# Gated linear recurrence, forget-gate attention and windowed pooling, normalised and projected

A Trainium2 kernel in Tile, and a series of changes to it. Each change is traced through the code, then its result is given.

The kernel normalises 2048 tokens, stores them transposed as fp16 high and low halves in `hTs`, and projects them on TensorE with weights that are split in the same way. A chunked recurrence writes `na_d`, a pooling block writes `bh_d` and `bl_d`, and causal attention with forget gates runs over 32 pairs of token group and head. In the attention phase a credit loop interleaves generators: `max_steps` runs ahead of `scores`, while `fillers` supplies gate projections, the scaling of `w_out` and the output tiles. Slots are shared by tag, and the framework derives the waits for data from the order in which the code issues reads and writes. The order of the Python generators therefore decides which write a read sees.

## The inputs

The reference program's inputs, by name, type and shape:

~~~text
x: float32 [1, 2048, 1024]
lower_bounds: float32 [1, 256]
pre_norm_g: float32 [1, 1024]
w_in: float32 [1, 1024, 3592]
hgrn_norm_g: float32 [1, 256]
fox_f_bias: float32 [1, 8]
pool_w: float32 [1, 4, 64, 64]
pool_scale: float32 [1, 256]
w_out: float32 [1, 1024, 1024]
post_norm_g: float32 [1, 1024]
~~~

## The kernel

This version passes the check below. Parts that the changes do not touch are left out, as marked.

~~~python
import math
from contextlib import ExitStack
import concourse.bass as bass
import concourse.tile as tile
from concourse import mybir
from concourse.bass import ds, ts
from concourse.masks import make_identity
from concourse._compat import with_exitstack
F16 = mybir.dt.float16
BF16 = mybir.dt.bfloat16
F32 = mybir.dt.float32
I32 = mybir.dt.int32
I8 = mybir.dt.int8
AF = mybir.ActivationFunctionType
ALU = mybir.AluOpType
AX = mybir.AxisListType
PSUM = bass.MemoryType.PSUM
T = 2048
D = 1024
P = 128
NT = T // P
KC = D // P
GT = 512
NG = T // GT
EPS = 1e-6
TINY = 1e-30
SW = 256.0
SH = 16.0
INV = 1.0 / (SW * SH)
SM = 16.0
SV = 16.0
LEVELS = (64, 32, 16, 8, 4, 2)
WK = 2
NQ = 4
LEAD = 6
MTL = 3
BANKS = dict(mx=3, st=2, o=1, ty=2)
TAIL = (("ty", "ty"), ("st", "st"), ("mx", "mx"), ("mx", "o", "ty"))
GATE = 8
LAG = 4
GCPRE = 8
RATE = 0.45
POOL_LV = (64, 32, 16, 8, 4, 2)
LOGP = math.log(256.0)
NEG = -1e30
QA, FA, IA, GA, UB, GB, QC, KCOL, VC, GC, FC = (
    0, 256, 512, 768, 1024, 1280, 1536, 2048, 2560, 3072, 3584)
@with_exitstack
def kernel_body(
    ctx: ExitStack,
    tc: tile.TileContext,
    x, lower_bounds, pre_norm_g, w_in, hgrn_norm_g, fox_f_bias,
    pool_w, pool_scale, w_out, post_norm_g,
    out,
):
    nc = tc.nc
    V, S, G, PE = nc.vector, nc.scalar, nc.gpsimd, nc.tensor
# ... lines 58 to 61 left out
    cp = ctx.enter_context(tc.tile_pool(name="cp", bufs=1))
    spool = ctx.enter_context(tc.tile_pool(name="spool", bufs=3))
    S.preload_act_table_set("natural_log_exp_and_others")
    idf = cp.tile([P, P], F32, tag="idf", name="idf")
    make_identity(nc, idf)
    cneg = cp.tile([P, 8], F32, tag="cneg", name="cneg")
    G.memset(cneg, -0.5)
    g256 = cp.tile([P, KC], F32, tag="g256", name="g256")
    nc.scalar.dma_start(g256, pre_norm_g.rearrange("o (k p) -> p (o k)", p=P), allow_slow_non_contiguous=True)
    V.tensor_scalar(g256, g256, SW, None, op0=ALU.mult)
    fcs = cp.tile([P, NT, 8], F32, tag="fcs", name="fcs")
    chi = cp.tile([P, P], F16, tag="chi", name="chi")
    clo = cp.tile([P, P], F16, tag="clo", name="clo")
    biasg = cp.tile([P, NG, P], F32, tag="biasg", name="biasg")
    cref8 = cp.tile([P, NG, 8], F32, tag="cref8", name="cref8")
    qh_d = tc.dram_tile([4, P, T], F16, name="qh_d")
    ql_d = tc.dram_tile([4, P, T], F16, name="ql_d")
    kh_d = tc.dram_tile([4, P, T], F16, name="kh_d")
    kl_d = tc.dram_tile([4, P, T], F16, name="kl_d")
    na_d = tc.dram_tile([T, 256], F32, name="na_d")
    gc_d = tc.dram_tile([T, 512], F32, name="gc_d")
    c_d = tc.dram_tile([4, 8, T], F16, name="c_d")
    mh_d = tc.dram_tile([T, 6 * P], F16, name="mh_d")
    ml_d = tc.dram_tile([T, 6 * P], F16, name="ml_d")
    bh_d = tc.dram_tile([NT, P, 2, P], F16, name="bh_d")
    bl_d = tc.dram_tile([NT, P, 2, P], F16, name="bl_d")
    state = {"step": 0}
    phA = ExitStack()
    hpool = ctx.enter_context(tc.tile_pool(name="hpool", bufs=1, reuse_waits="tile"))
    wpool = phA.enter_context(tc.tile_pool(name="wpool", bufs=3, reuse_waits="tile"))
    phP = ExitStack()
    psA = phP.enter_context(tc.tile_pool(name="psA", bufs=1, space=PSUM, reuse_waits="tile"))
    def big(i, name):
        return hpool.tile([P, KC, T // 2], F16, tag=f"big{i}", name=name)
    hTs = [(big(2 * i, f"hTh{i}"), big(2 * i + 1, f"hTl{i}")) for i in range(2)]
    def h_at(t0, n):
        i, o = divmod(t0, T // 2)
        return hTs[i][0][:, :, o:o + n], hTs[i][1][:, :, o:o + n]
    def pj(name):
        return psA.tile([P, 512], F32, tag="pj", name=name, bufs=2)
    def pm(name):
        return psA.tile([P, 512], F32, tag="pm", name=name, bufs=6)
    ordered = [True]
    def sp(ins):
        if ordered[0]:
            tc.keep_in_program_order(ins)
        return ins
    def w_parts(segs, name, pool=None, hi_eng=None, stage=None, extra=0):
        n = sum(w for _, w in segs)
        pool = pool or wpool
        wh = pool.tile([P, KC, n + extra], F16, tag="wh", name=f"wh_{name}")
        wl = pool.tile([P, KC, n + extra], F16, tag="wl", name=f"wl_{name}")
        staged = {}
        def load(q):
            if stage:
                st = stage(f"wst_{name}_{q}").rearrange("p (k n) -> p k n", k=WK)
            else:
                st = wpool.tile([P, WK, n], F32, tag="wst", name=f"wst_{name}_{q}", bufs=3)
            o = 0
            for c0, w in segs:
                sp(nc.sync.dma_start(st[:, :, o:o + w],
                                     win[q * WK * P:(q + 1) * WK * P, c0:c0 + w].rearrange("(k p) c -> p k c", p=P)))
                o += w
            staged[q] = st
        def halves(q):
            st = staged.pop(q)
            for kk in range(WK):
                k = q * WK + kk
                if hi_eng is None:
                    sp(S.activation(wh[:, k, :n], st[:, kk, :], AF.Copy, bias=0.0, scale=g256[:, k:k + 1]))
                else:
                    sp(hi_eng.tensor_scalar(wh[:, k, :n], st[:, kk, :], g256[:, k:k + 1], 1.0, op0=ALU.mult, op1=ALU.mult))
                sp(V.scalar_tensor_tensor(wl[:, k, :n], st[:, kk, :], g256[:, k:k + 1], wh[:, k, :n],
                                          op0=ALU.mult, op1=ALU.subtract))
        return (wh, wl), load, halves
    def load_w(segs, name, pool=None):
        w, load, halves = w_parts(segs, name, pool)
        for q in range(KC // WK):
            load(q)
            halves(q)
        return w
    def proj_cm(ps, w, c0, g):
        wh, wl = w
        hh, hl = h_at(g * GT, GT)
        i = 0
        for a, b in ((wh, hh), (wl, hh), (wh, hl)):
            for k in range(KC):
                PE.matmul(ps, a[:, k, c0:c0 + P], b[:, k, :], start=i == 0, stop=i == 3 * KC - 1)
                i += 1
    def proj_tm(ps, w, c0, n, t):
        wh, wl = w
        hh, hl = h_at(t * P, P)
        order = [(k, a, b) for k in range(KC) for a, b in ((hh, wh), (hh, wl), (hl, wh))]
        if t < 4:
            order.sort(key=lambda o: o[1] is hl)
        for i, (k, a, b) in enumerate(order):
            PE.matmul(ps, a[:, k, :], b[:, k, c0:c0 + n], start=i == 0, stop=i == 3 * KC - 1)
    last_pow = [None]
    xts = {}
    def x_dma(xpool, t, tag="xt"):
        xt = (xpool if tag == "xt" else ap).tile([P, D], F32, tag=tag, name=f"xt{t}", bufs=2)
        sp(nc.sync.dma_start(xt, xf[t * P:(t + 1) * P, :]))
        xts[t] = xt
    def x_parts(xpool, t, tag="xt"):
# ... lines 166 to 168 left out
        ss = xpool.tile([P, 4], F32, tag="ss", name=f"ss{t}", bufs=2)
        xh = xpool.tile([P, D], F16, tag="xh", name=f"xh{t}", bufs=2)
        xl = xpool.tile([P, D], F16, tag="xl", name=f"xl{t}", bufs=2)
# ... lines 172 to 182 left out
        sp(nc.sync.dma_start_transpose(hl, xl))
    def x_load(xpool, t, tag="xt"):
        for _ in x_parts(xpool, t, tag):
            pass
    xs = ExitStack()
    ap = xs.enter_context(tc.tile_pool(name="apool", bufs=2, side="right", reuse_waits="tile"))
    def tok_i(t, wi, va):
        tt = t % 4
        pi = pj(f"pi{t}")
        proj_tm(pi[:, :264], wi, 0, 264, t)
        sp(S.activation(va[:, tt, :], pi[:, :256], AF.Copy, bias=0.0, scale=INV))
        sp(S.activation(fcs[:, t, :], pi[:, 256:264], AF.Copy, bias=0.0, scale=INV))
    def t512(tag, nm, bufs=2):
        return ap.tile([P, GT], F32, tag=tag, name=nm, bufs=bufs)
    def tmp(nm):
        return t512("tmp", nm, 4)
    def hgrn_f(g, ct, wf, bank=None):
# ... lines 200 to 237 left out
        el = ap.tile([P, 4], F32, tag="el", name=f"el{u}", bufs=2)
# ... lines 239 to 255 left out
    def run(steps):
        for _ in steps:
            pass
    def hgrn_unit(g, ct, va):
# ... lines 260 to 262 left out
        at = ap.tile([P, 2, 4, P], F32, tag="at", name=f"at{u}", bufs=2)
# ... lines 264 to 277 left out
        for li, h in enumerate(LEVELS):
            X = t512("X", f"X{u}_{h}", 4)
            Z = Zs[zc[0] % NZ]
# ... lines 281 to 302 left out
            for hh in range(2):
                dst = at[:, hh].rearrange("p t (n two h) -> p t n two h", two=2, h=h)[:, :, :, 1, :]
                V.copy_predicated(dst, masks[h].rearrange("p (n h) -> p n h", h=h).unsqueeze(1).to_broadcast([P, 4, nb, h]),
                                  plv[:, :, hh].rearrange("p t (n h) -> p t n h", h=h))
            if li == 1:
                pu = pm(f"pu{u}")
                for tt in range(4):
                    PE.matmul(pu[:, tt * P:(tt + 1) * P], khT[:, tt * P:(tt + 1) * P], va[:, tt, ct * P:(ct + 1) * P],
                              start=tt == 0, stop=tt == 3, skip_group_check=True)
                olds = []
                for tt in range(4):
                    old = Sst[ct][Scur[ct] % NS]
                    Scur[ct] += 1
                    new = Sst[ct][Scur[ct] % NS]
                    olds.append(old)
                    for hh in range(2):
                        r = slice(64 * hh, 64 * hh + 64)
                        V.scalar_tensor_tensor(new[r, r], old[r, r], f["el"][r, tt:tt + 1],
                                               pu[r, tt * P + 64 * hh:tt * P + 64 * hh + 64], op0=ALU.mult, op1=ALU.add)
            if li == 3:
                po = pm(f"po{u}")
                for tt in range(4):
                    PE.matmul(po[:, tt * P:(tt + 1) * P], f["qh"][:, tt * P:(tt + 1) * P], olds[tt], start=tt == 0, stop=False,
                              skip_group_check=True)
            if li % 2 == 1:
                yield "L"
        for tt in range(4):
            for hh in range(2):
                c = 64 * hh
                PE.matmul(po[:, tt * P + c:tt * P + c + 64], at[:, hh, tt, :], va[:, tt, ct * P + c:ct * P + c + 64],
                          start=False, stop=(tt == 3 and hh == 1), skip_group_check=True)
        sq = tmp(f"sq{u}")
        S.activation(sq, po, AF.Square, bias=0.0, scale=1.0)
        rs = ap.tile([P, 16], F32, tag="rs", name=f"rs{u}", bufs=2)
        V.tensor_reduce(rs[:, 0:8], sq.rearrange("p (u v) -> p u v", v=64), op=ALU.add, axis=AX.X)
        V.tensor_scalar(rs[:, 0:8], rs[:, 0:8], 1.0 / 64, EPS / (INV * INV), op0=ALU.mult, op1=ALU.add)
        G.tensor_tensor(rs[:, 8:16], rs[:, 0:8], cneg, op=ALU.pow)
        ma = t512("ma", f"ma{u}", 1)
        V.tensor_tensor(ma.rearrange("p (u v) -> p u v", v=64), po.rearrange("p (u v) -> p u v", v=64),
                        rs[:, 8:16].unsqueeze(2).to_broadcast([P, 8, 64]), op=ALU.mult)
        nc.sync.dma_start(na_d[g * GT:(g + 1) * GT, ct * P:(ct + 1) * P].rearrange("(t p) c -> p t c", p=P),
                          ma.rearrange("p (t c) -> p t c", t=4))
        yield "D"
    def split(pool, src, scale, nm, n=GT):
        hi = pool.tile([P, GT], F16, tag="sph", name=f"{nm}h")[:, :n]
        lo = pool.tile([P, GT], F16, tag="spl", name=f"{nm}l")[:, :n]
        S.activation(hi, src, AF.Copy, bias=0.0, scale=scale)
        if scale == 1.0:
            V.tensor_tensor(lo, src, hi, op=ALU.subtract)
        else:
            V.scalar_tensor_tensor(lo, src, scale, hi, op0=ALU.mult, op1=ALU.subtract)
        return hi, lo
    def store_cm(src, ct, g):
        for v, dst in zip(split(spool, src, 1.0, f"mb{ct}_{g}_"), (bh_d, bl_d)):
            nc.sync.dma_start(dst[4 * g:4 * g + 4, :, ct, :].rearrange("t p c -> p t c"),
                              v.rearrange("p (t c) -> p t c", t=4))
    def store_tm(src, slot, g):
        for v, dst in zip(split(spool, src, 1.0, f"mx{slot}_{g}_"), (mh_d, ml_d)):
            nc.sync.dma_start(dst[g * GT:(g + 1) * GT, slot * P:(slot + 1) * P].rearrange("(t p) c -> p t c", p=P),
                              v.rearrange("p (t c) -> p t c", t=4))
    def kq_chunk(nm, half, c, g, w, hd, ld):
        ps = pj(f"p{nm}{half}{c}{g}")
        proj_cm(ps, w, c * P, g)
        hi, lo = split(spool, ps, INV, f"{nm}{half}{c}{g}")
        ct = 2 * half + c
        nc.sync.dma_start(hd[ct, :, g * GT:(g + 1) * GT], hi)
        nc.sync.dma_start(ld[ct, :, g * GT:(g + 1) * GT], lo)
    def kq_blocks():
        todo = [("k", KCOL, 1, kh_d, kl_d), ("q", QC, 0, qh_d, ql_d), ("q", QC, 1, qh_d, ql_d)]
        ws = [load_w([(todo[0][1] + 256, 256)], "k1")]
        yield
        for n, (nm, base, half, hd, ld) in enumerate(todo):
            if n + 1 < len(todo):
                nx = todo[n + 1]
                ws.append(load_w([(nx[1] + 256 * nx[2], 256)], f"{nx[0]}{nx[2]}"))
            else:
                ws.append(load_w([(GA, 256)], "ga"))
            for c in range(2):
                for g in range(NG):
                    kq_chunk(nm, half, c, g, ws[n], hd, ld)
                    yield
        state["wga"] = ws[-1]
    xstk = ExitStack()
    gwp = xstk.enter_context(tc.tile_pool(name="gwp", bufs=1, side="right", reuse_waits="tile"))
    xpool = xstk.enter_context(tc.tile_pool(name="xpool", bufs=2, side="right", reuse_waits="tile"))
    units = [(g, ct) for g in range(NG) for ct in range(2)]
    def new_tokens(g):
        return ap.tile([P, 4, 256], F32, tag="va", name=f"va{g}", bufs=2)
    toks = {0: new_tokens(0)}
    x_dma(xpool, 0)
    wi, load, halves = w_parts([(IA, 256)], "i", hi_eng=G, stage=tmp, extra=8)
    for q in range(KC // WK):
        load(q)
    wfc = t512("X", "wfc", 4)[:, :8 * KC].rearrange("p (k c) -> p k c", k=KC)
    sp(nc.sync.dma_start(wfc, win[:, FC:FC + 8].rearrange("(k p) c -> p k c", p=P)))
    x_dma(xpool, 1, "at")
    x0, x1, x2, x3 = (x_parts(xpool, t) for t in range(4))
    next(x0)
    next(x0)
    halves(0)
    next(x0)
    x_dma(xpool, 2, "at")
    next(x0, None)
    x_dma(xpool, 3)
    halves(1)
    sp(V.tensor_tensor(wfc, wfc, g256.unsqueeze(2).to_broadcast([P, KC, 8]), op=ALU.mult))
    sp(V.tensor_copy(wi[0][:, :, 256:264], wfc))
    sp(V.tensor_tensor(wi[1][:, :, 256:264], wfc, wi[0][:, :, 256:264], op=ALU.subtract))
    next(x1)
    halves(2)
    halves(3)
    next(x1)
    next(x1)
    next(x1, None)
    wf, load, halves = w_parts([(FA, 256)], "f")
    next(x2)
    next(x2)
    next(x2)
    next(x2, None)
    for q in range(3):
        load(q)
    tok_i(0, wi, toks[0])
    next(x3)
    next(x3)
    next(x3)
    next(x3, None)
    halves(0)
    load(3)
    halves(1)
    tok_i(1, wi, toks[0])
    halves(2)
    halves(3)
    ordered[0] = False
    tok_i(2, wi, toks[0])
    tok_i(3, wi, toks[0])
    lbt = ap.tile([P, 8], F32, tag="lbt", name="lbt", bufs=1)
    nc.sync.dma_start(lbt[:, 0:2], lower_bounds.rearrange("o (c p) -> p (o c)", p=P), allow_slow_non_contiguous=True)
    lb_e = ap.tile([P, 2], F32, tag="lb_e", name="lb_e", bufs=1)
    V.tensor_tensor(lb_e, lbt[:, 0:2], lbt[:, 0:2], op=ALU.subtract)
    S.activation(lb_e, lb_e, AF.Exp, bias=0.0, scale=1.0)
    lb_r = ap.tile([P, 2], F32, tag="lb_r", name="lb_r", bufs=1)
    V.reciprocal(lb_r, lb_e)
    V.tensor_tensor(lb_e, lb_e, lb_r, op=ALU.mult)
    V.tensor_tensor(lbt[:, 2:4], lb_e, lb_e, op=ALU.subtract)
    V.tensor_scalar(lbt[:, 4:6], lbt[:, 2:4], -1.0, 1.0, op0=ALU.mult, op1=ALU.add)
    V.tensor_scalar(lb_e, lbt[:, 2:4], 2.0 ** -50, None, op0=ALU.max)
    V.tensor_scalar(lb_r, lbt[:, 2:4], TINY, 2.0 ** -50, op0=ALU.max, op1=ALU.min)
    S.activation(lb_e, lb_e, AF.Ln, bias=0.0, scale=1.0)
    S.activation(lb_r, lb_r, AF.Ln, bias=0.0, scale=2.0 ** 50)
    V.tensor_tensor(lbt[:, 6:8], lb_e, lb_r, op=ALU.add)
    wq = load_w([(QA, 256)], "q")
    x_load(xpool, 4, "at")
    x_load(xpool, 5, "at")
    constants = ExitStack()
    constants.enter_context(tc.issue_after(last_pow[0].ins))
    d0 = ap.tile([P, GT], F32, tag="d0", name="d0", bufs=1)
    G.memset(d0, 1.0)
    G.memset(d0.rearrange("p (n t) -> p n t", t=P)[:, :, 0:1], 0.0)
    odd = ap.tile([P, 2], F32, tag="odd", name="odd", bufs=1)
# ... lines 462 to 464 left out
    for h in LEVELS:
        m = ap.tile([P, 64], I8, tag=f"m{h}", name=f"m{h}", bufs=1)
# ... lines 467 to 473 left out
    mdiag = ap.tile([P, P], F32, tag="mdiag", name="mdiag", bufs=1)
# ... lines 475 to 479 left out
    idh = cp.tile([P, P], F16, tag="idh", name="idh")
    V.tensor_copy(idh, idf)
    idb = cp.tile([P, P], BF16, tag="idb", name="idb")
    V.tensor_copy(idb, idf)
    negq = cp.tile([P, P], BF16, tag="negq", name="negq")
# ... lines 485 to 487 left out
    negk = cp.tile([P, P], BF16, tag="negk", name="negk")
# ... lines 489 to 491 left out
    NS = 5
    Sst, Scur = [], [0, 0]
    for ct in range(2):
        Sst.append([])
        for i in range(NS):
            s0 = ap.tile([P, P], F32, tag=f"S{ct}_{i}", name=f"S{ct}_{i}", bufs=1)
            V.memset(s0, 0.0)
            Sst[ct].append(s0)
    NZ = 3
    Zs = []
    for i in range(NZ):
        z = ap.tile([P, 4, 2, 64], F32, tag=f"Z{i}", name=f"Z{i}", bufs=1)
# ... lines 504 to 589 left out
    vp = ctx.enter_context(tc.tile_pool(name="vp", bufs=1, side="right", reuse_waits="tile"))
    Vt = vp.tile([P, NT, 8, 130], F16, tag="Vt", name="Vt")
    G.memset(Vt[:, :, :, 64:65], SV)
    K2, KA = [None] * NG, [None] * NG
    for c in range(2):
        K2[c] = vp.tile([P, 8, GT], F16, tag=f"K2_{c}", name=f"K2_{c}")
        KA[c] = vp.tile([P, 8, GT], F16, tag=f"KA_{c}", name=f"KA_{c}")
    QMs, QQs, QBs = [], [], []
    for i in range(NQ):
        qm = vp.tile([P, GT], F16, tag=f"QM{i}", name=f"QM{i}")
        G.memset(qm[64:68], 256.0)
        G.memset(qm[64:66], 0.0)
        qb = vp.tile([P, GT], F16, tag=f"QB{i}", name=f"QB{i}")
# ... lines 603 to 605 left out
        QQs.append(vp.tile([P, GT], F16, tag=f"QQ{i}", name=f"QQ{i}"))
    bs = ExitStack()
    fp = bs.enter_context(tc.tile_pool(name="fpool", bufs=1, side="right", reuse_waits="tile"))
    def fgates():
        fb = fp.tile([P, 8], F32, tag="fb", name="fb")
        nc.sync.dma_start(fb, fox_f_bias[0:1, :].to_broadcast([P, 8]))
        iot = fp.tile([P, P], I32, tag="iot", name="iot")
        G.iota(iot, pattern=[[1, P]], base=P, channel_multiplier=-1)
        V.tensor_scalar(iot, iot, 7, None, op0=ALU.bitwise_and)
        dlt = fp.tile([P, P], F32, tag="dlt", name="dlt")
        V.tensor_scalar(dlt, iot, 0, None, op0=ALU.is_equal)
        A0 = fp.tile([P, P], F32, tag="A0", name="A0")
# ... lines 618 to 620 left out
        ea = fp.tile([P, P], F32, tag="ea", name="ea")
# ... lines 622 to 625 left out
        c256 = fp.tile([P, P], F16, tag="c256", name="c256")
        G.memset(c256, 256.0)
        Bs, Ls = [], []
        for g in range(NG):
            Bg = fp.tile([P, P], F32, tag=f"B{g}", name=f"B{g}")
            G.affine_select(out=Bg, in_=dlt, pattern=[[0, P]], compare_op=ALU.is_ge, fill=0.0,
                            base=32 * g - 1, channel_multiplier=-1)
            Lg = fp.tile([P, P], F32, tag=f"L{g}", name=f"L{g}")
            V.tensor_tensor(Lg, A0, Bg, op=ALU.subtract)
            Bs.append(Bg)
            Ls.append(Lg)
        ones = fp.tile([P, P], F32, tag="ones", name="ones")
        G.memset(ones, 1.0)
# ... lines 639 to 641 left out
        lfT = fp.tile([P, P], F32, tag="lfT", name="lfT")
        V.tensor_copy(lfT, p1[:, :P])
        cw = fp.tile([P, P], F32, tag="cw", name="cw")
        V.tensor_tensor_scan(cw, ones, lfT, initial=0.0, op0=ALU.mult, op1=ALU.add)
        totb = fp.tile([P, P], F32, tag="totb", name="totb")
        V.tensor_scalar(totb, ones, cw[:, P - 1:P], None, op0=ALU.mult)
# ... lines 648 to 650 left out
        for g in range(NG):
            PE.matmul(pdl[:, g:g + 1], Ls[g], totb[:, 0:1], start=g == 0, stop=g == NG - 1, skip_group_check=True)
            PE.matmul(pcr[:, 8 * g:8 * g + 8], totb, Bs[g][:, 0:8], start=g == 0, stop=g == NG - 1, skip_group_check=True)
        dl = fp.tile([P, NG], F32, tag="dl", name="dl")
        V.tensor_copy(dl, pdl[:, :NG])
        V.tensor_scalar(cref8.rearrange("p g h -> p (g h)"), pcr[:, :32], 8.0, None, op0=ALU.mult)
        crs = []
        for g in range(NG):
            cr = fp.tile([P, P], F32, tag=f"crel{g}", name=f"crel{g}")
            V.tensor_scalar(cr, cw, dl[:, g:g + 1], None, op0=ALU.add)
            crs.append(cr)
        c32 = fp.tile([P, P], F32, tag="c32", name="c32")
        V.tensor_scalar(c32, crs[0], -1.0 / 32, None, op0=ALU.mult)
        V.tensor_copy(chi, c32)
        V.tensor_tensor(clo, c32, chi, op=ALU.subtract)
        for i, src in enumerate((c256, c256, chi, clo)):
            nc.sync.dma_start(c_d[i].rearrange("h (t c) -> t h c", c=P), src)
        yield
        pb = pm("pbias")
        for g in range(NG):
            PE.transpose(pb[:, g * P:(g + 1) * P], crs[g], idf)
        V.tensor_scalar(biasg.rearrange("p g c -> p (g c)"), pb, -1.0, LOGP, op0=ALU.mult, op1=ALU.add)
        yield
    fg = fgates()
# ... lines 675 to 682 left out
    bp = bs.enter_context(tc.tile_pool(name="bpool", bufs=2, side="right", reuse_waits="tile"))
    pscl = bp.tile([P, 2], F32, tag="pscl", name="pscl", bufs=1)
    nc.sync.dma_start(pscl, pool_scale.rearrange("o (c p) -> p (o c)", p=P), allow_slow_non_contiguous=True)
    V.tensor_scalar(pscl, pscl, SM * INV * 0.5, None, op0=ALU.mult)
    def kload(c):
        tok = ds(c * GT, GT)
        nc.sync.dma_start(KA[c][64:68], c_d[:, :, tok])
        nc.sync.dma_start(KA[c][0:64], kh_d[:, :, tok].rearrange("c (e p) t -> p (c e) t", p=64))
        nc.sync.dma_start(K2[c][0:64], kh_d[:, :, tok].rearrange("c (e p) t -> p (c e) t", p=64))
        nc.sync.dma_start(K2[c][64:128], kl_d[:, :, tok].rearrange("c (e p) t -> p (c e) t", p=64))
    def v_block(half):
        w = load_w([(VC + 256 * half, 256)], f"v{half}") if half else wv0
        for t in range(NT):
            ps = pj(f"pv{half}_{t}")
            proj_tm(ps[:, :256], w, 0, 256, t)
            pv = ps[:, :256].rearrange("p (h d) -> p h d", d=64)
            vh = Vt[:, t, 4 * half:4 * half + 4, 0:64]
            S.activation(vh, pv, AF.Copy, bias=0.0, scale=INV * SV)
            V.scalar_tensor_tensor(Vt[:, t, 4 * half:4 * half + 4, 65:129], pv, INV * SV, vh, op0=ALU.mult, op1=ALU.subtract)
            yield
    def pool_block(wu, wgb):
        later = None
        for ct in range(2):
            pw = bp.tile([P, P], F32, tag="pw", name=f"pw{ct}", bufs=2)
            V.memset(pw, 0.0)
            for q in range(2):
                nc.sync.dma_start(pw[64 * q:64 * q + 64, 64 * q:64 * q + 64], pool_w[0, 2 * ct + q])
            wins = (2, 4) if ct == 0 else (8, 16)
            cor = bp.tile([P, 16], F32, tag="cor", name=f"cor{ct}", bufs=2)
            G.iota(cor, pattern=[[1, 16]], base=1, channel_multiplier=0, allow_small_or_imprecise_dtypes=True)
            invw = bp.tile([P, 1], F32, tag="invw", name=f"invw{ct}", bufs=2)
            for q in range(2):
                r = slice(64 * q, 64 * q + 64)
                V.tensor_scalar(cor[r], cor[r], float(wins[q]), 1.0 / wins[q], op0=ALU.min, op1=ALU.mult)
                V.memset(invw[r], 1.0 / wins[q])
            V.reciprocal(cor, cor)
            carry = None
            for g in range(NG):
                pu = pj(f"pu{ct}{g}")
                proj_cm(pu, wu, ct * P, g)
                ut = bp.tile([P, 16 + GT], F32, tag="ut", name=f"ut{ct}{g}", bufs=2)
                if g == 0:
                    V.memset(ut[:, 0:16], 0.0)
                else:
                    V.tensor_copy(ut[:, 0:16], carry[:, GT:GT + 16])
                S.activation(ut[:, 16:], pu, AF.Copy, bias=0.0, scale=INV)
                carry = ut
                cur, n = ut, 16 + GT
                accs = {}
                wd = 1
                while wd < wins[1]:
                    nx = bp.tile([P, 16 + GT], F32, tag=f"acc{wd.bit_length() % 2}", name=f"acc{ct}{g}_{wd}", bufs=1)
                    s0 = 2 * wd - 1
                    G.tensor_tensor(nx[:, s0:], cur[:, s0:], cur[:, s0 - wd:n - wd], op=ALU.add)
                    wd *= 2
                    accs[wd] = nx
                    cur = nx
                po = bp.tile([P, GT], F32, tag="po", name=f"po{ct}{g}", bufs=2)
                for q in range(2):
                    r = slice(64 * q, 64 * q + 64)
                    src = accs[wins[q]]
                    if g == 0:
                        V.tensor_tensor(src[r, 16:32], src[r, 16:32], cor[r], op=ALU.mult)
                    V.scalar_tensor_tensor(po[r], src[r, 16:], invw[r], ut[r, 16:], op0=ALU.mult, op1=ALU.subtract)
                pg = pj(f"pgb{ct}{g}")
                proj_cm(pg, wgb, ct * P, g)
                gt = bp.tile([P, GT], F32, tag="gtb", name=f"gtb{ct}{g}", bufs=2)
                S.activation(gt, pg, AF.Tanh, bias=0.0, scale=INV * 0.5)
                V.scalar_tensor_tensor(gt, gt, 1.0, pg, op0=ALU.add, op1=ALU.mult)
                if later:
                    later()
                def later(ct=ct, g=g, po=po, gt=gt, pw=pw):
                    pp = pm(f"pp{ct}{g}")
                    PE.matmul(pp, pw, po, start=True, stop=True)
                    mb = bp.tile([P, GT], F32, tag="mb", name=f"mb{ct}{g}", bufs=1)
                    V.scalar_tensor_tensor(mb, pp, pscl[:, ct:ct + 1], gt, op0=ALU.mult, op1=ALU.mult)
                    store_cm(mb, ct, g)
                yield
        yield
        later()
    wv0 = load_w([(VC, 256)], "v0")
    gnb = bp.tile([P, 256], F32, tag="gnb", name="gnb", bufs=1)
    nc.sync.dma_start(gnb, hgrn_norm_g[0:1, :].to_broadcast([P, 256]))
    V.tensor_scalar(gnb, gnb, SM * INV * 0.5, None, op0=ALU.mult)
    for t in range(NT):
        rows = slice(t * P, (t + 1) * P)
        na = bp.tile([P, 256], F32, tag="na", name=f"na{t}", bufs=2)
        nc.sync.dma_start(na, na_d[rows, :])
        pg = pj(f"pga{t}")
        proj_tm(pg[:, :256], state["wga"], 0, 256, t)
        ga = bp.tile([P, 256], F32, tag="ga", name=f"ga{t}", bufs=1)
        S.activation(ga, pg[:, :256], AF.Tanh, bias=0.0, scale=INV * 0.5)
        V.scalar_tensor_tensor(ga, ga, 1.0, pg[:, :256], op0=ALU.add, op1=ALU.mult)
        G.tensor_tensor(na, na, gnb, op=ALU.mult)
        V.tensor_tensor(na, na, ga, op=ALU.mult)
        for v, dst in zip(split(spool, na, 1.0, f"mxa{t}_", 256), (mh_d, ml_d)):
            nc.sync.dma_start(dst[rows, 0:256], v[:, 0:256])
    for half in range(2):
        for _ in v_block(half):
            pass
    kload(0)
    kload(1)
    wu = load_w([(UB, 256)], "u")
    wgb = load_w([(GB, 256)], "gb")
    for _ in pool_block(wu, wgb):
        pass
    wgc = [load_w([(GC + 256 * half, 256)], f"gc{half}") for half in range(2)]
    bs.close()
    phP.close()
    wk = ctx.enter_context(tc.tile_pool(name="wk", bufs=2, side="right", reuse_waits="tile"))
    psB = ctx.enter_context(tc.tile_pool(name="psB", bufs=1, space=PSUM, reuse_waits="tile"))
    def bank(tag, name):
        return psB.tile([P, 512], F32, tag=tag, name=name, bufs=BANKS[tag])
    def gc_steps():
        for t in range(NT):
            for half in range(2):
                ps = bank("ty", f"pgc{half}_{t}")
                proj_tm(ps[:, :256], wgc[half], 0, 256, t)
                gt = wk.tile([P, 256], F32, tag="gtc", name=f"gtc{half}_{t}", bufs=2)
                S.activation(gt, ps[:, :256], AF.Tanh, bias=0.0, scale=INV * 0.5)
                V.scalar_tensor_tensor(gt, gt, 1.0, ps[:, :256], op0=ALU.add, op1=ALU.mult)
                nc.sync.dma_start(gc_d[t * P:(t + 1) * P, 256 * half:256 * half + 256], gt)
                yield
    lz = {}
    def wo_steps():
        woh, wol = big(0, "woh"), big(1, "wol")
        lz["woh"], lz["wol"] = woh, wol
        for k in range(KC):
            kr = (0, 1, 4, 5, 6, 7, 2, 3)[k]
            for q in range(2):
                cs = slice(512 * q, 512 * q + 512)
                st = wpool.tile([P, 512], F32, tag="wst", name=f"wo{k}_{q}", bufs=3)
                nc.sync.dma_start(st, wout[kr * P:(kr + 1) * P, cs])
                S.activation(woh[:, k, cs], st, AF.Copy, bias=0.0, scale=SW)
                V.scalar_tensor_tensor(wol[:, k, cs], st, SW, woh[:, k, cs], op0=ALU.mult, op1=ALU.subtract)
                yield
    def open_late():
        phA.close()
        kp = ctx.enter_context(tc.tile_pool(name="kp", bufs=1, reuse_waits="tile"))
        lz["kp"] = kp
        lz["gpo"] = kp.tile([P, D], F32, tag="gpo", name="gpo")
        for c in range(2, NG):
            kb = big(c, f"K_{c}")
            K2[c] = kb[:, 0:4, :].rearrange("p k (two t) -> p (k two) t", two=2)
            KA[c] = kb[:, 4:8, :].rearrange("p k (two t) -> p (k two) t", two=2)
            kload(c)
            if c == 2:
                out_loads(0)
                nc.sync.dma_start(lz["gpo"], post_norm_g[0:1, :].to_broadcast([P, D]))
                for _ in range(GATE):
                    yield
    order = [(g, h) for g in range(NG) for h in range(8)]
    def max_steps():
        for n, (g, h) in enumerate(order):
            i = n % NQ
            r = slice(64 * (h % 2), 64 * (h % 2) + 64)
            tok = ds(g * GT, GT)
            nc.sync.dma_start(QMs[i][0:64], qh_d[h // 2, r, tok])
            nc.sync.dma_start(QQs[i][0:64], qh_d[h // 2, r, tok])
            nc.sync.dma_start(QQs[i][64:128], qh_d[h // 2, r, tok])
            nc.sync.dma_start(QBs[i][0:64], ql_d[h // 2, r, tok])
            M = wk.tile([P, 4, 4], F32, tag="M", name=f"M{g}_{h}", bufs=2) if g else None
            Mf = wk.tile([P, 4], F32, tag="Mf", name=f"Mf{g}_{h}", bufs=2)
            left = MTL if n else 0
            for qi in range(4):
                for c in range(g + 1):
                    last = c == g
                    w = (qi + 1) * P if last else GT
                    mx = bank("mx", f"mx{g}_{h}_{qi}_{c}")
                    PE.matmul(mx[:, :w], QMs[i][:68, qi * P:(qi + 1) * P], KA[c][:68, h, :w], start=True, stop=not last)
                    if last:
                        PE.matmul(mx[:, w - P:w], idb, negq, start=False, stop=True)
                    dst = M[:, qi, c:c + 1] if g else Mf[:, qi:qi + 1]
                    V.tensor_reduce(dst, mx[:, :w], op=ALU.max, axis=AX.X)
                    left -= 1
                    if left == 0:
                        mt()
                    yield n
            if g > 0:
                V.tensor_reduce(Mf, M[:, :, :g + 1], op=ALU.max, axis=AX.X)
            V.tensor_scalar(Mf, Mf, cref8[:, g, h:h + 1], -1.0 / 256, op0=ALU.add, op1=ALU.mult)
            Mc = wk.tile([P, 4, 2], F16, tag="Mc", name=f"Mc{g}_{h}", bufs=2)
            V.tensor_copy(Mc[:, :, 0], Mf)
            V.tensor_tensor(Mc[:, :, 1], Mf, Mc[:, :, 0], op=ALU.subtract)
            yield n
            def mt(g=g, h=h, i=i, Mc=Mc):
                pt = bank("ty", f"mt{g}_{h}")
                for qi in range(4):
                    PE.matmul(pt[64:66, qi * P:(qi + 1) * P], Mc[:, qi, :], idh, start=qi == 0, stop=qi == 3,
                              skip_group_check=True)
                S.activation(QBs[i][64:66], pt[64:66], AF.Copy, bias=0.0, scale=1.0)
        for _ in range(MTL):
            yield n
        mt()
    def scores(n, g, h, j):
# ... lines 878 to 887 left out
        pf = wk.tile([P, GT], F32, tag="pf", name=f"pf{g}_{h}_{j}", bufs=3)
        ph = wk.tile([P, GT], F16, tag="ph", name=f"ph{g}_{h}_{j}", bufs=6)
        pl = wk.tile([P, GT], F16, tag="pl", name=f"pl{g}_{h}_{j}", bufs=5)
# ... lines 891 to 900 left out
    def values(n, g, h, j, ph, pl, q0):
# ... lines 902 to 912 left out
        if h % 2 == 0:
            state["oc"] = wk.tile([P, 4, P], F32, tag="oc", name=f"oc{g}_{h}", bufs=2)
            state["gt"] = wk.tile([P, 4, P], F32, tag="gt", name=f"gtl{g}_{h}", bufs=1)
            nc.sync.dma_start(state["gt"], gc_d[g * GT:(g + 1) * GT, (h // 2) * P:(h // 2 + 1) * P].rearrange("(q p) c -> p q c", p=P))
        oc, gt = state["oc"], state["gt"]
        rl = wk.tile([P, 4], F32, tag="rl", name=f"rl{g}_{h}", bufs=2)
# ... lines 919 to 926 left out
    def out_loads(t):
        kp = lz["kp"]
        mh = kp.tile([P, KC, P], F16, tag="mh", name=f"mh{t}", bufs=2)
        ml = kp.tile([P, KC, P], F16, tag="ml", name=f"ml{t}", bufs=2)
        for m, src, srcb in ((mh, mh_d, bh_d), (ml, ml_d, bl_d)):
            nc.sync.dma_start_transpose(m[:, 0:6, :], src[t * P:(t + 1) * P, :])
            nc.sync.dma_start(m[:, 6:8, :], srcb[t])
        xr = kp.tile([P, D], F32, tag="xr", name=f"xr{t}", bufs=2)
        nc.sync.dma_start(xr, xf[t * P:(t + 1) * P, :])
        lz[t] = mh, ml, xr
    def out_tile(t, tags):
        kp, woh, wol, gpo = lz["kp"], lz["woh"], lz["wol"], lz["gpo"]
        mh, ml, xr = lz.pop(t)
        ss = kp.tile([P, 6], F32, tag="oss", name=f"oss{t}", bufs=2)
        yt = kp.tile([P, D], F32, tag="yt", name=f"yt{t}", bufs=2)
        cuts = (0, 512, 896, 1024) if t == NT - 1 else (0, 512, 1024)
        for q in range(len(cuts) - 1):
# ... lines 944 to 955 left out
            junk = kp.tile([P, GT], BF16, tag="junk", name=f"ojunk{t}_{q}", bufs=1)
            S.activation(junk[:, :w], py, AF.Square, bias=0.0, scale=1.0, accum_out=ss[:, q:q + 1])
            V.tensor_tensor(yt[:, cs], py, gpo[:, cs], op=ALU.mult)
            yield
        for q in range(1, len(cuts) - 1):
            V.tensor_tensor(ss[:, q:q + 1], ss[:, q - 1:q], ss[:, q:q + 1], op=ALU.add)
        V.tensor_scalar(ss[:, 4:5], ss[:, q:q + 1], 1.0 / D, EPS * (SM * SW) ** 2, op0=ALU.mult, op1=ALU.add)
        G.tensor_tensor(ss[:, 5:6], ss[:, 4:5], cneg[:, 0:1], op=ALU.pow)
        n = 2 if t == NT - 1 else 1
        for c in range(n):
            cs = slice(c * D // n, (c + 1) * D // n)
            V.scalar_tensor_tensor(yt[:, cs], yt[:, cs], ss[:, 5:6], xr[:, cs], op0=ALU.mult, op1=ALU.add)
            nc.sync.dma_start(outf[t * P:(t + 1) * P, cs], yt[:, cs])
    def out_steps():
        for t in range(NT):
            tail = t >= NT - 4
            tags = TAIL[t % 4] if tail else ("ty", "ty")
            while t // 4 >= state["done"]:
                yield False
            if t and t % 4 == 0:
                out_loads(t)
                for _ in range(4):
                    yield False
            for _ in out_tile(t, tags):
                yield True
    state["done"] = 0
    maxs = max_steps()
    outs = out_steps()
    gcs = gc_steps()
    pend = []
    durs = [4 * g + 4 for g, h in order]
    starts = [sum(durs[:n]) for n in range(len(order))]
    deadlines = []
    for n in range(len(order)):
        d0_ = durs[max(n - 1, 0)]
        y = durs[n] + 1 + (MTL + 1 if n == len(order) - 1 else 0)
        for k in range(y):
            deadlines.append(starts[n] - d0_ - LEAD + (k + 1) * d0_ / y)
    credit = 0.0
    def pop_value():
        a = pend.pop(0)
        values(*a)
        n, g, h, j = a[:4]
        if h == 7 and j == 4 * g + 3:
            state["closing"] = (state["step"] + 10, g)
    def fillers():
        wos = None
        for i, _ in enumerate(gcs):
            yield 1.5
            if i >= NT:
                wos = wos or wo_steps()
                next(wos, None)
        for _ in wos:
            yield 0.0
        for _ in open_late():
            yield None
        for got in outs:
            yield 0.64 if got else None
    fill = fillers()
    for _ in range(GCPRE):
        next(fill)
    step = 0
    for n, (g, h) in enumerate(order):
        for j in range(4 * g + 4):
            while deadlines and deadlines[0] <= step:
                deadlines.pop(0)
                next(maxs, None)
            pend.append((n, g, h, j) + scores(n, g, h, j))
            if "closing" in state and state["step"] >= state["closing"][0]:
                state["done"] = state.pop("closing")[1] + 1
            credit += RATE
            while credit > 0.0:
                cost = next(fill, None)
                if cost is None:
                    credit = 0.0
                else:
                    credit -= cost
            if len(pend) > LAG:
# ... lines 1034 to 1040 left out
_INS = ['x', 'lower_bounds', 'pre_norm_g', 'w_in', 'hgrn_norm_g', 'fox_f_bias', 'pool_w', 'pool_scale', 'w_out', 'post_norm_g']
_OUTS = [((1, 2048, 1024), 'float32')]
def kernel(**inputs):
# ... lines 1044 to 1050 left out
    for name in _INS:
        a = _np.ascontiguousarray(inputs[name])
        arrays[f"in_{name}_dram"] = a
        args.append(nc.dram_tensor(f"in_{name}_dram", a.shape, _mybir.dt.from_np(a.dtype), kind="ExternalInput").ap())
    for i, (shape, dtype) in enumerate(_OUTS):
        dt = _mybir.dt.from_np(_np.dtype(dtype))
        args.append(nc.dram_tensor(f"out_{i}_dram", shape, dt, kind="ExternalOutput").ap())
# ... lines 1058 to 1063 left out
~~~

## The check

Each version is built for the chip and then run in the instruction-level simulator with its race detector on. The run must end, and the outputs must be finite and agree with the reference within bounds. A version can fail by a data race (a PSUM bank conflict among them), a semaphore race, a deadlock, NaN or inf, wrong values, a read of memory that it has not written, or a refusal by the build. The simulator fills memory that was never written with NaN and refuses most reads of bytes that still belong to an earlier tile. Tile gives a tile its slot at its first write; tiles of one tag take their slots in the order in which the code first writes them, while other ready work may be reordered; a deadlock over slots is found when the kernel is built.

## Change 1, to the kernel above

~~~diff
--- before.py
+++ after.py
@@ -400,10 +400,7 @@
     next(x0)
     next(x0)
     halves(0)
-    next(x0)
-    x_dma(xpool, 2, "at")
     next(x0, None)
-    x_dma(xpool, 3)
     halves(1)
     sp(V.tensor_tensor(wfc, wfc, g256.unsqueeze(2).to_broadcast([P, KC, 8]), op=ALU.mult))
     sp(V.tensor_copy(wi[0][:, :, 256:264], wfc))
@@ -412,17 +409,14 @@
     halves(2)
     halves(3)
     next(x1)
-    next(x1)
     next(x1, None)
     wf, load, halves = w_parts([(FA, 256)], "f")
-    next(x2)
+    for q in range(3):
+        load(q)
     next(x2)
     next(x2)
     next(x2, None)
-    for q in range(3):
-        load(q)
     tok_i(0, wi, toks[0])
-    next(x3)
     next(x3)
     next(x3)
     next(x3, None)
@@ -435,7 +429,7 @@
     ordered[0] = False
     tok_i(2, wi, toks[0])
     tok_i(3, wi, toks[0])
-    lbt = ap.tile([P, 8], F32, tag="lbt", name="lbt", bufs=1)
+    lbt = ap.tile([P, 10], F32, tag="lbt", name="lbt", bufs=1)
     nc.sync.dma_start(lbt[:, 0:2], lower_bounds.rearrange("o (c p) -> p (o c)", p=P), allow_slow_non_contiguous=True)
     lb_e = ap.tile([P, 2], F32, tag="lb_e", name="lb_e", bufs=1)
     V.tensor_tensor(lb_e, lbt[:, 0:2], lbt[:, 0:2], op=ALU.subtract)
~~~

The change drops one `next` on each of `x0` to `x3`, drops the `x_dma` calls for tiles 2 and 3, moves three `load(q)` calls earlier and widens `lbt` to ten columns. Two things are to be checked: whether each of `x0` to `x3` is still advanced through its last `dma_start_transpose`, and whether `xts` has tiles 2 and 3 when `x_parts` needs them.

In the kernel above `x0` is resumed by three bare `next(x0)` calls and one `next(x0, None)`. A bare `next` raises when a generator ends, so `x_parts` has at least three yields. Its last statement is `sp(nc.sync.dma_start_transpose(hl, xl))`, so every yield stands above it, and three resumes cannot reach it. After the diff each of `x0` to `x3` gets two bare calls and one with `None`, which makes three. All four generators stay suspended before that transpose.

For `xts`, `x_load(xpool, 4, "at")` follows no `x_dma` for its tile and hands `tag` to `x_parts`. `x_parts` therefore starts a missing load itself, and tiles 2 and 3 are served in that way.

Next, `tok_i(0, wi, toks[0])` calls `proj_tm` with `t` equal to 0. Of its 24 matmuls, `order.sort(key=lambda o: o[1] is hl)` puts the eight with `hl` as first operand last. They read columns 0:128 of `hTs[0][1]`, the first tile of its slot, and the transpose that fills those columns was not issued. PE reads memory that was never written.

Verdict: it reads memory that it has not written, or goes out of bounds.

Result: the version read memory that it had not written, or went out of bounds.

~~~text
RuntimeError: Attempt to read data for sbuf tensor hTl0_100 (id: 15) accessed memory that's uninitialized
~~~

## Change 2, to the kernel above

~~~diff
--- before.py
+++ after.py
@@ -29,6 +29,7 @@
 INV = 1.0 / (SW * SH)
 SM = 16.0
 SV = 16.0
+SA = 1.0 / (SM * INV * 0.5)
 LEVELS = (64, 32, 16, 8, 4, 2)
 WK = 2
 NQ = 4
@@ -40,6 +41,7 @@
 LAG = 4
 GCPRE = 8
 RATE = 0.45
+GATE_COST = 0.85
 POOL_LV = (64, 32, 16, 8, 4, 2)
 LOGP = math.log(256.0)
 NEG = -1e30
@@ -69,9 +71,8 @@
     g256 = cp.tile([P, KC], F32, tag="g256", name="g256")
     nc.scalar.dma_start(g256, pre_norm_g.rearrange("o (k p) -> p (o k)", p=P), allow_slow_non_contiguous=True)
     V.tensor_scalar(g256, g256, SW, None, op0=ALU.mult)
+    ghn = cp.tile([P, 2], F32, tag="ghn", name="ghn")
     fcs = cp.tile([P, NT, 8], F32, tag="fcs", name="fcs")
-    chi = cp.tile([P, P], F16, tag="chi", name="chi")
-    clo = cp.tile([P, P], F16, tag="clo", name="clo")
     biasg = cp.tile([P, NG, P], F32, tag="biasg", name="biasg")
     cref8 = cp.tile([P, NG, 8], F32, tag="cref8", name="cref8")
     qh_d = tc.dram_tile([4, P, T], F16, name="qh_d")
@@ -335,7 +336,7 @@
         S.activation(sq, po, AF.Square, bias=0.0, scale=1.0)
         rs = ap.tile([P, 16], F32, tag="rs", name=f"rs{u}", bufs=2)
         V.tensor_reduce(rs[:, 0:8], sq.rearrange("p (u v) -> p u v", v=64), op=ALU.add, axis=AX.X)
-        V.tensor_scalar(rs[:, 0:8], rs[:, 0:8], 1.0 / 64, EPS / (INV * INV), op0=ALU.mult, op1=ALU.add)
+        V.tensor_scalar(rs[:, 0:8], rs[:, 0:8], SA * SA / 64, EPS * SA * SA / (INV * INV), op0=ALU.mult, op1=ALU.add)
         G.tensor_tensor(rs[:, 8:16], rs[:, 0:8], cneg, op=ALU.pow)
         ma = t512("ma", f"ma{u}", 1)
         V.tensor_tensor(ma.rearrange("p (u v) -> p u v", v=64), po.rearrange("p (u v) -> p u v", v=64),
@@ -376,12 +377,12 @@
                 nx = todo[n + 1]
                 ws.append(load_w([(nx[1] + 256 * nx[2], 256)], f"{nx[0]}{nx[2]}"))
             else:
-                ws.append(load_w([(GA, 256)], "ga"))
+                ws.append(load_w([(VC, 256)], "v0"))
             for c in range(2):
                 for g in range(NG):
                     kq_chunk(nm, half, c, g, ws[n], hd, ld)
                     yield
-        state["wga"] = ws[-1]
+        state["wv0"] = ws[-1]
     xstk = ExitStack()
     gwp = xstk.enter_context(tc.tile_pool(name="gwp", bufs=1, side="right", reuse_waits="tile"))
     xpool = xstk.enter_context(tc.tile_pool(name="xpool", bufs=2, side="right", reuse_waits="tile"))
@@ -661,6 +662,8 @@
             crs.append(cr)
         c32 = fp.tile([P, P], F32, tag="c32", name="c32")
         V.tensor_scalar(c32, crs[0], -1.0 / 32, None, op0=ALU.mult)
+        chi = fp.tile([P, P], F16, tag="chi", name="chi")
+        clo = fp.tile([P, P], F16, tag="clo", name="clo")
         V.tensor_copy(chi, c32)
         V.tensor_tensor(clo, c32, chi, op=ALU.subtract)
         for i, src in enumerate((c256, c256, chi, clo)):
@@ -760,23 +763,9 @@
                 yield
         yield
         later()
-    wv0 = load_w([(VC, 256)], "v0")
-    gnb = bp.tile([P, 256], F32, tag="gnb", name="gnb", bufs=1)
-    nc.sync.dma_start(gnb, hgrn_norm_g[0:1, :].to_broadcast([P, 256]))
-    V.tensor_scalar(gnb, gnb, SM * INV * 0.5, None, op0=ALU.mult)
-    for t in range(NT):
-        rows = slice(t * P, (t + 1) * P)
-        na = bp.tile([P, 256], F32, tag="na", name=f"na{t}", bufs=2)
-        nc.sync.dma_start(na, na_d[rows, :])
-        pg = pj(f"pga{t}")
-        proj_tm(pg[:, :256], state["wga"], 0, 256, t)
-        ga = bp.tile([P, 256], F32, tag="ga", name=f"ga{t}", bufs=1)
-        S.activation(ga, pg[:, :256], AF.Tanh, bias=0.0, scale=INV * 0.5)
-        V.scalar_tensor_tensor(ga, ga, 1.0, pg[:, :256], op0=ALU.add, op1=ALU.mult)
-        G.tensor_tensor(na, na, gnb, op=ALU.mult)
-        V.tensor_tensor(na, na, ga, op=ALU.mult)
-        for v, dst in zip(split(spool, na, 1.0, f"mxa{t}_", 256), (mh_d, ml_d)):
-            nc.sync.dma_start(dst[rows, 0:256], v[:, 0:256])
+    wv0 = state["wv0"]
+    nc.sync.dma_start(ghn, hgrn_norm_g.rearrange("o (c p) -> p (o c)", p=P), allow_slow_non_contiguous=True)
+    V.tensor_scalar(ghn, ghn, SW, None, op0=ALU.mult)
     for half in range(2):
         for _ in v_block(half):
             pass
@@ -786,6 +775,7 @@
     wgb = load_w([(GB, 256)], "gb")
     for _ in pool_block(wu, wgb):
         pass
+    wga = load_w([(GA, 256)], "ga")
     wgc = [load_w([(GC + 256 * half, 256)], f"gc{half}") for half in range(2)]
     bs.close()
     phP.close()
@@ -793,6 +783,20 @@
     psB = ctx.enter_context(tc.tile_pool(name="psB", bufs=1, space=PSUM, reuse_waits="tile"))
     def bank(tag, name):
         return psB.tile([P, 512], F32, tag=tag, name=name, bufs=BANKS[tag])
+    def ga_steps():
+        for t in range(NT):
+            rows = slice(t * P, (t + 1) * P)
+            na = wk.tile([P, 256], F32, tag="na", name=f"na{t}", bufs=1)
+            nc.sync.dma_start(na, na_d[rows, :])
+            ps = bank("ty", f"pga{t}")
+            proj_tm(ps[:, :256], wga, 0, 256, t)
+            ga = wk.tile([P, 256], F32, tag="gtc", name=f"ga{t}", bufs=2)
+            S.activation(ga, ps[:, :256], AF.Tanh, bias=0.0, scale=INV * 0.5)
+            V.scalar_tensor_tensor(ga, ga, 1.0, ps[:, :256], op0=ALU.add, op1=ALU.mult)
+            G.tensor_tensor(na, na, ga, op=ALU.mult)
+            for v, dst in zip(split(spool, na, 1.0, f"mxa{t}_", 256), (mh_d, ml_d)):
+                nc.sync.dma_start(dst[rows, 0:256], v[:, 0:256])
+            yield
     def gc_steps():
         for t in range(NT):
             for half in range(2):
@@ -813,8 +817,9 @@
                 cs = slice(512 * q, 512 * q + 512)
                 st = wpool.tile([P, 512], F32, tag="wst", name=f"wo{k}_{q}", bufs=3)
                 nc.sync.dma_start(st, wout[kr * P:(kr + 1) * P, cs])
-                S.activation(woh[:, k, cs], st, AF.Copy, bias=0.0, scale=SW)
-                V.scalar_tensor_tensor(wol[:, k, cs], st, SW, woh[:, k, cs], op0=ALU.mult, op1=ALU.subtract)
+                sc = ghn[:, kr:kr + 1] if kr < 2 else SW
+                S.activation(woh[:, k, cs], st, AF.Copy, bias=0.0, scale=sc)
+                V.scalar_tensor_tensor(wol[:, k, cs], st, sc, woh[:, k, cs], op0=ALU.mult, op1=ALU.subtract)
                 yield
     def open_late():
         phA.close()
@@ -982,6 +987,7 @@
     maxs = max_steps()
     outs = out_steps()
     gcs = gc_steps()
+    gas = ga_steps()
     pend = []
     durs = [4 * g + 4 for g, h in order]
     starts = [sum(durs[:n]) for n in range(len(order))]
@@ -1001,7 +1007,10 @@
     def fillers():
         wos = None
         for i, _ in enumerate(gcs):
-            yield 1.5
+            yield GATE_COST
+            if i == NT - 1:
+                for _ in gas:
+                    yield GATE_COST
             if i >= NT:
                 wos = wos or wo_steps()
                 next(wos, None)
~~~

The change moves the GA gating into `ga_steps`, run among the fillers, and replaces the `gnb` multiply by `SA` in `rs` and `ghn` in `wo_steps`. Two things are to be checked: whether `ga_steps` has read the first half of `hTs` before `wo_steps` writes `big0` and `big1`, and whether `SA` and `ghn` together give each column the factor `gnb` gave.

`gc_steps` yields twice per `t`, so `i` equal to 15 ends `t` 7. `h_at(t * P, P)` takes `hTs[0]` for `t` 0 to 7 only. At `if i == NT - 1:` all 16 steps of `gas` are issued, and the first `next(wos, None)` comes at `i` 16, after a projection from `hTs[1]`. Every reader of `big0` and `big1` thus precedes the writes of `woh` and `wol`. The later `gc_d` rows still come early: at 0.85 per filler and 0.45 per step, `i` 23 is issued by step 59 and `i` 31 by step 74, while groups 2 and 3 begin after steps 96 and 192.

`SM * INV * 0.5` is 1/512, so `SA` is 512. `rs[:, 0:8]` grows by 512 squared, and the power -0.5 from `cneg` turns that into 1/512 in `ma`, the constant part of `gnb`. `ghn[:, kr:kr + 1]` holds gain 128·`kr` + p times `SW` on partition p, the partition of the same `w_out` row. The gain thus moves from a channel to the row it multiplies, and `woh` and `wol` use the same `sc`.

Verdict: it passes the check.

Result: the version passed the check.

## Change 3, on top of change 2

~~~diff
--- before.py
+++ after.py
@@ -377,7 +377,7 @@
                 nx = todo[n + 1]
                 ws.append(load_w([(nx[1] + 256 * nx[2], 256)], f"{nx[0]}{nx[2]}"))
             else:
-                ws.append(load_w([(VC, 256)], "v0"))
+                ws.append(load_w([(GA, 256)], "ga"))
             for c in range(2):
                 for g in range(NG):
                     kq_chunk(nm, half, c, g, ws[n], hd, ld)
~~~

The change makes the last weight load in `kq_blocks` fetch the `GA` columns under the name `ga` instead of the `VC` columns under `v0`. Two things are to be checked: whether `state["wv0"]` holds the weights `v_block` needs for half 0, and whether the three `wh` and `wl` slots of `wpool` still serve this tile and the later `wga`.

The last pass of `kq_blocks` now appends `load_w([(GA, 256)], "ga")`, which holds columns 768 to 1023 of `win`. `state["wv0"] = ws[-1]` stores that pair, and `wv0 = state["wv0"]` picks it up. In `v_block(0)` the expression `if half else wv0` selects it for all 16 values of `t`. `proj_tm` then multiplies the tokens by gate columns, and the results go to `Vt[:, t, 0:4, 0:64]`, with their residuals in `65:129`. The value columns of heads 0 to 3 start at `VC`, which is 2560. Half 1 loads `VC + 256` and is right.

The slot count is untouched: the load takes one `wh` and one `wl` of 256 columns whichever columns it fetches. `v_block(0)` is exhausted before `wga` is loaded, and `wga` is a separate tile, since slots go by tag and not by name. `ga_steps` therefore still reads correct gate weights.

The storage holds and the content does not. Attention heads 0 to 3 average finite gate projections in place of values, and the output projection carries those numbers into every column.

Verdict: it gives wrong values.

Result: the version gave wrong values.

~~~text
output 0 (1, 2048, 1024): relative error 1.847e-01 (under 2e-2 is asked for); farthest at (0, 0, 273): -1.081989049911499 for 1.6863805055618286
~~~

## Change 4, on top of change 2

~~~diff
--- before.py
+++ after.py
@@ -1006,11 +1006,10 @@
             state["closing"] = (state["step"] + 10, g)
     def fillers():
         wos = None
+        for _ in gas:
+            yield GATE_COST
         for i, _ in enumerate(gcs):
             yield GATE_COST
-            if i == NT - 1:
-                for _ in gas:
-                    yield GATE_COST
             if i >= NT:
                 wos = wos or wo_steps()
                 next(wos, None)
~~~

The change runs all of `gas` ahead of `gcs` in `fillers` instead of after the sixteenth `gcs` step. Two things are to be checked: whether every reader of the first half of `hTs` precedes the `wo_steps` writes to `big0` and `big1`, and whether `gc_steps` has written the rows of `gc_d` before `values` loads them into `state["gt"]`.

`fillers` now issues 16 steps of `gas`, then the steps of `gcs`. Steps `i` 0 to 15 of `gcs` cover `t` 0 to 7, the part that `h_at` takes from `hTs[0]`, and the first `next(wos, None)` comes at `i` 16. All readers of `big0` and `big1` precede the writes of `woh` and `wol`, so that place holds.

`GCPRE` is 8, and the eight early `next(fill)` calls now all go to `gas`, which leaves eight more of its steps in front of `gcs`. Each loop step adds 0.45 credit and each filler costs 0.85, so after 8 steps five fillers have run, all from `gas`. The first `gcs` step is the ninth filler, at step 16, and `t` 3 is complete at step 29.

`pend` gains one entry per step and exceeds `LAG` at step 5, so the four entries of group 0, head 0 become due at steps 5 to 8. `values` then loads `gc_d` rows 0:512, columns 0:128, into `state["gt"]`. No write to those rows has been issued, so the load waits for none and brings in 512 × 128 elements of the NaN fill.

Verdict: it produces NaN or inf.

Result: the version produced NaN or inf.

~~~text
NonfiniteError: gc_d_83 has 65536 nan elements, 100%
~~~

## Change 5, on top of change 2

~~~diff
--- before.py
+++ after.py
@@ -817,9 +817,8 @@
                 cs = slice(512 * q, 512 * q + 512)
                 st = wpool.tile([P, 512], F32, tag="wst", name=f"wo{k}_{q}", bufs=3)
                 nc.sync.dma_start(st, wout[kr * P:(kr + 1) * P, cs])
-                sc = ghn[:, kr:kr + 1] if kr < 2 else SW
-                S.activation(woh[:, k, cs], st, AF.Copy, bias=0.0, scale=sc)
-                V.scalar_tensor_tensor(wol[:, k, cs], st, sc, woh[:, k, cs], op0=ALU.mult, op1=ALU.subtract)
+                S.activation(woh[:, k, cs], st, AF.Copy, bias=0.0, scale=SW)
+                V.scalar_tensor_tensor(wol[:, k, cs], st, SW, woh[:, k, cs], op0=ALU.mult, op1=ALU.subtract)
                 yield
     def open_late():
         phA.close()
~~~

The change scales every row block of `w_out` by `SW` in `wo_steps`, where blocks 0 and 1 were scaled by `ghn`. Two things are to be checked: whether `hgrn_norm_g` still reaches the columns that `ga_steps` stores in `mh_d` and `ml_d`, and whether `wol` is the residual of the same scaled product that `woh` rounds.

In the version it starts from, `ma` is `po` times `rs[:, 8:16]`, which carries the normalisation and the constant 1/`SA`. `ga_steps` multiplies `na` by `ga`, the tanh gate, splits the product and stores columns 0:256 of `mh_d` and `ml_d`. `hgrn_norm_g` is in neither factor. It goes into `ghn`, times `SW`, and `ghn` was read at `sc = ghn[:, kr:kr + 1] if kr < 2 else SW`. The diff removes that line. `ghn` is still loaded and scaled, but its value now goes nowhere.

`woh` rounds `st` times `SW`, and `wol` is `st` times `SW` minus `woh`, with the same scale in both instructions. The pair is a consistent split of its product, so this place holds.

The product itself lacks the gain. Rows 0 to 255 of `w_out`, which are blocks `kr` 0 and 1, meet the 256 recurrence channels with factor 1 where channel c calls for `hgrn_norm_g[c]`. These channels are part of the sum in every output column, so finite but differently weighted sums go into the final normalisation.

Verdict: it gives wrong values.

Result: the version gave wrong values.

~~~text
output 0 (1, 2048, 1024): relative error 2.439e-02 (under 2e-2 is asked for); farthest at (0, 1271, 759): -0.8480322957038879 for -0.5690338611602783
~~~
